# A change to a kernel

A Trainium2 kernel in Tile for eight cores. Each change is traced through the code before it is run; then its result is given, and at the end why.

## The inputs

From the reference program:

~~~python
D_MODEL = 1024
BATCH = 1
SEQ = 256
DEPTH = 2
N_BRANCH = 4
D_BRANCH = 256
S5_GROUP = 16
S5_GROUPS = D_BRANCH // S5_GROUP
S5_STATE = 64
HEAD_DIM = 64
FOX_HEADS = D_BRANCH // HEAD_DIM
SB_HEADS = D_BRANCH // HEAD_DIM
Q_BLOCK = 128
CONV_WIDTH = 31
D_FF = 2816
N_EXPERTS = 8
TOP_K = 2
D_FF_EXPERT = 2816
N_DENSE = (DEPTH + 1) // 2
N_MOE = DEPTH // 2
EPS = 1e-6
N_S5_IN = D_BRANCH
N_FOX_QKV = 3 * D_BRANCH
N_FOX_F = FOX_HEADS
N_CONV_IN = 2 * D_BRANCH
N_SB_QKV = 3 * D_BRANCH
N_GATES = N_BRANCH * D_MODEL
D_PROJ = N_S5_IN + N_FOX_QKV + N_FOX_F + N_CONV_IN + N_SB_QKV + N_GATES
SPLIT_POINTS = [N_S5_IN,
                N_S5_IN + N_FOX_QKV,
                N_S5_IN + N_FOX_QKV + N_FOX_F,
                N_S5_IN + N_FOX_QKV + N_FOX_F + N_CONV_IN,
                N_S5_IN + N_FOX_QKV + N_FOX_F + N_CONV_IN + N_SB_QKV]
kernel_name = "hybrid_s5_fox_conformer_stickbreak_moe"
~~~

The reference program's inputs, by name, type and shape, before any split over the cores:

~~~text
x: bfloat16 [1, 256, 1024]
g_mix: bfloat16 [2, 1024]
w_in: bfloat16 [2, 1024, 6404]
b_forget: bfloat16 [2, 4]
fox_q_gain: bfloat16 [2, 64]
fox_k_gain: bfloat16 [2, 64]
sb_q_gain: bfloat16 [2, 64]
sb_k_gain: bfloat16 [2, 64]
s5_lam_re: bfloat16 [2, 16, 64]
s5_lam_im: bfloat16 [2, 16, 64]
s5_log_dt: bfloat16 [2, 16]
s5_b_re: bfloat16 [2, 16, 64, 16]
s5_b_im: bfloat16 [2, 16, 64, 16]
s5_c_re: bfloat16 [2, 16, 16, 64]
s5_c_im: bfloat16 [2, 16, 16, 64]
s5_d: bfloat16 [2, 256]
s5_w_glu: bfloat16 [2, 256, 256]
conv_w: bfloat16 [2, 31, 256]
conv_b: bfloat16 [2, 256]
conv_ln_g: bfloat16 [2, 256]
conv_ln_b: bfloat16 [2, 256]
w_branch: bfloat16 [2, 4, 256, 1024]
w_out: bfloat16 [2, 1024, 1024]
g_ffn: bfloat16 [2, 1024]
ffn_w1: bfloat16 [1, 1024, 2816]
ffn_w3: bfloat16 [1, 1024, 2816]
ffn_w2: bfloat16 [1, 2816, 1024]
router_w: bfloat16 [1, 1024, 8]
router_b: bfloat16 [1, 8]
moe_w1: bfloat16 [1, 8, 1024, 2816]
moe_w3: bfloat16 [1, 8, 1024, 2816]
moe_w2: bfloat16 [1, 8, 2816, 1024]
~~~

## The kernel

This version passes the check below. Parts that the changes do not touch are left out, as marked.

~~~python
import math
import numpy as np
from concourse import mybir
import concourse.bass as bass
F32 = mybir.dt.float32
F16 = mybir.dt.float16
BF = mybir.dt.bfloat16
AF = mybir.ActivationFunctionType
OP = mybir.AluOpType
AX = mybir.AxisListType
C8 = ("core_a", "core_b", "hbm")
RG = [list(range(8))]
EPS = 1e-6
NEG = -1e30
MAGIC = 12582912.0
TWO_PI = 6.283185307179586
GELU_C = 0.7978845608028654
def input_shard_spec():
    return {
        "w_branch": (None, None, None, C8),
        "w_out": (None, None, C8),
        "ffn_w1": (None, None, C8),
        "ffn_w3": (None, None, C8),
        "ffn_w2": (None, None, C8),
        "moe_w1": (None, C8, None, None),
        "moe_w3": (None, C8, None, None),
        "moe_w2": (None, C8, None, None),
        "b_forget": (None, ("core_a", "core_b")),
        "s5_lam_re": (None, C8, None),
        "s5_lam_im": (None, C8, None),
        "s5_log_dt": (None, C8),
        "s5_b_re": (None, C8, None, None),
        "s5_b_im": (None, C8, None, None),
        "s5_c_re": (None, C8, None, None),
        "s5_c_im": (None, C8, None, None),
        "s5_d": (None, C8),
        "conv_w": (None, None, C8),
        "conv_b": (None, C8),
    }
class AP_:
    def __init__(self, ap):
        self.ap = ap
    def __getitem__(self, i):
        return self.ap[i]
def kernel(tc, ins, outs):
    nc = tc.nc
    ins = {k: v[:] for k, v in ins.items()}
    V, S, P, T = nc.vector, nc.scalar, nc.gpsimd, nc.tensor
    pid = nc.partition_id()
    head = pid // 2
    vpid = (pid % 2) * 128
    CAP = 96
    import contextlib
    with contextlib.ExitStack() as st:
        const = st.enter_context(tc.sbuf_pool(name="const", bufs=1))
        wts = st.enter_context(tc.sbuf_pool(name="wts", bufs=1))
        act = st.enter_context(tc.sbuf_pool(name="act", bufs=1))
        tmp = st.enter_context(tc.sbuf_pool(name="tmp", bufs=2))
        psum = st.enter_context(tc.psum_pool(name="psum", bufs=7))
        psw = st.enter_context(tc.psum_pool(name="psw", bufs=1))
        def ps(shape, dt=F32):
            full = psum.tile([128, 2048 // mybir.dt.size(dt)], dt, name="ps", tag="ps")
            n = 1
            for s in shape[1:]:
                n *= s
            ap = full[0:shape[0], 0:n]
            if len(shape) == 3:
                ap = ap.rearrange("p (a b) -> p a b", a=shape[1])
            if len(shape) == 4:
                ap = ap.rearrange("p (a b c) -> p a b c", a=shape[1], b=shape[2])
            return ap
        TAGS = {"f1": ([128, 256], F32, 6), "f2": ([128, 2, 256], F32, 2), "h1": ([128, 256], F16, 5), "h2": ([128, 2, 256], F16, 8)}
        def tr(shape, dt=F32, tag=None, bufs=None):
            n = 1
            for x in shape[1:]:
                n *= x
            if n in (256, 512) and tag not in ("mse", "RB") and dt in (F32, F16, BF):
                key = ("f" if dt == F32 else "h") + str(n // 256)
                full = tmp.tile([128, n], dt, name=key, tag=key, bufs=TAGS[key][2])
                ap = full[0:shape[0], :]
                if len(shape) == 3:
                    ap = ap.rearrange("p (a b) -> p a b", a=shape[1])
                return AP_(ap)
            return tmp.tile(shape, dt, name=tag or "tr", tag=tag or ("tr%s_%s" % ("x".join(map(str, shape[1:])), mybir.dt.size(dt))), **({"bufs": bufs} if bufs else {}))
        wsrc = const.tile([128, 512], F16, name="wsrc")
        nc.vector.memset(wsrc[:], 0.0)
        wdst = psw.tile([128, 512], F32, name="wdst")
        def warm(n):
            for _ in range(n):
                T.matmul(wdst[:], wsrc[:, 0:128], wsrc[:], start=True, stop=True)
        class Bulk:
            ahead = 2.7
            def __init__(self):
                self.hist, self.queue = [], []
            def cost(self, ap):
                n = 2
                for x in ap.shape:
                    n *= x
                return max(n / 336e3 * (1 if ap.shape[-1] >= 256 else 2), 0.02)
            def dma_start(self, **kw):
                d = nc.sync.dma_start(**kw)
                t = 0.0
                for e, c in reversed(self.hist):
                    t += c
                    if t > self.ahead:
                        self.after(d, e)
                        break
                self.hist.append((d, self.cost(kw["out"])))
                return d
            def after(self, d, e):
                tc.add_manual_dep(d.ins, e.ins.name, mybir.DependencyInfo(mybir.DependencyClass.Sync, mybir.DependencyReason.DATA), reason="pace")
            def pump(self, n, gate=None):
                for kw in self.queue[:n]:
                    d = self.dma_start(**kw)
                    if gate is not None:
                        self.after(d, gate)
                        gate = None
                del self.queue[:n]
        class Later:
            def dma_start(self, **kw):
                bulk.queue.append(kw)
        bulk = Bulk()
        later = Later()
        st.enter_context(tc.manual_schedule(engines={mybir.EngineType.Activation, mybir.EngineType.PE, mybir.EngineType.DVE, mybir.EngineType.Pool, mybir.EngineType.SP}))
        xtok = act.tile([128, 2, 1024], BF, name="xtok", tag="xk")
        for j in range(2):
            nc.sync.dma_start(out=xtok[:, j, :], in_=ins["x"][0, 128 * j:128 * (j + 1), :])
        S.preload_act_table_set("exp_and_others")
        ones = const.tile([128, 128], F32, name="ones")
        V.memset(ones[:], 1.0)
        ident = const.tile([128, 128], F32, name="ident")
        P.affine_select(out=ident[:], in_=ones[:], pattern=[[-1, 128]], compare_op=OP.is_equal, fill=0.0, base=0, channel_multiplier=1)
        identb = const.tile([128, 128], BF, name="identb")
        V.tensor_copy(identb[:], ident[:])
        rowsA = const.tile([16, 128], BF, name="rowsA")
        S.dma_start(out=rowsA[:], in_=ins["g_mix"].rearrange("l (k p) -> (l k) p", p=128))
        rowsB = const.tile([16, 128], BF, name="rowsB")
        V.memset(rowsB[:], 0.0)
        cvn = const.tile([32, 2, 32], BF, name="cvn")
        V.memset(cvn[:], 0.0)
        bfg = const.tile([128, 2], BF, name="bfg")
        tabnp = np.zeros((8, 16), np.float32)
        for c in range(8):
            tabnp[c, 0] = 128.0 * (c % 2)
            tabnp[c, 8 + c] = 1.0
        tab = nc.inline_tensor(tabnp, name="percore")
        pc = const.tile([128, 16], F32, name="pc")
        rowsL = const.tile([4, 128], BF, name="rowsL")
        ldt = const.tile([128, 2], BF, name="ldt")
        P.dma_start(out=rowsL[0:2, :], in_=ins["s5_lam_re"].rearrange("l g p -> l (g p)"))
        P.dma_start(out=rowsL[2:4, :], in_=ins["s5_lam_im"].rearrange("l g p -> l (g p)"))
        for j in range(2):
            S.dma_start(out=ldt[64 * j:64 * j + 64, :], in_=ins["s5_log_dt"].rearrange("l j -> j l")[j:j + 1, :].to_broadcast([64, 2]), allow_slow_non_contiguous=True)
        S.dma_start(out=cvn[0:31, :, :], in_=ins["conv_w"].rearrange("l t c -> t l c"))
        bnat = const.tile([128, 2, 2, 16], BF, name="bnat")
        cnat = const.tile([32, 2, 2, 2, 64], BF, name="cnat")
        for a, nm in ((0, "s5_b_re"), (1, "s5_b_im")):
            P.dma_start(out=bnat[:, a, :, :], in_=ins[nm].rearrange("l j p h -> (j p) l h"))
        tvec = const.tile([128, 256], F32, name="tvec")
        BBN = [const.tile([128, 2, 32], F32, name="bbn%d" % l) for l in range(2)]
        for l in range(2):
            P.memset(BBN[l][:], 0.0)
        P.iota(tvec[:], pattern=[[1, 256]], base=0, channel_multiplier=0, allow_small_or_imprecise_dtypes=True)
        for a, nm in ((0, "s5_c_re"), (1, "s5_c_im")):
            src = ins[nm].rearrange("l j h p -> (j h) l p")
            for b in range(2):
                P.dma_start(out=cnat[:, a, :, b, :], in_=src)
        P.dma_start(out=rowsB[8:10, 0:32], in_=ins["s5_d"])
        P.dma_start(out=rowsB[10:12, 0:32], in_=ins["conv_b"])
        P.dma_start(out=bfg[96:97, :], in_=ins["b_forget"].rearrange("l h -> h l"), allow_slow_non_contiguous=True)
        P.dma_start(out=pc[:], in_=tab[bass.ds(pid, 1), :].to_broadcast([128, 16]))
        NMO = 12
        w1src = ins["moe_w1"][0, 0].rearrange("(k p) c -> p k c", p=128)
        w3src = ins["moe_w3"][0, 0].rearrange("(k p) c -> p k c", p=128)
        w2src = ins["moe_w2"][0, 0].rearrange("(k p) c -> p k c", p=128)
        mw1, mw3, mw2 = [], [], []
        def load_up(f, tiles=None, eng=later):
            for i, (lst, src) in enumerate(((mw1, w1src), (mw3, w3src))):
                if tiles is None:
                    t = wts.tile([128, 8, 256], BF, name="mo", tag="mo", bufs=NMO)[:]
                else:
                    t = tiles[i]
                for hk in range(2):
                    eng.dma_start(out=t[:, 4 * hk:4 * hk + 4, :], in_=src[:, 4 * hk:4 * hk + 4, 256 * f:256 * f + 256])
                lst.append(t)
        class Mixed:
            def __init__(self, eng):
                self.eng, self.n, self.big = eng, 0, []
            def dma_start(self, **kw):
                self.eng.dma_start(**kw)
                self.n += 1
                if self.n % 2 == 0 and self.big:
                    self.eng.dma_start(**self.big.pop(0))
            def rest(self):
                for kw in self.big:
                    self.eng.dma_start(**kw)
        class Take:
            def __init__(self, lst):
                self.lst = lst
            def dma_start(self, **kw):
                self.lst.append(kw)
        def rows_c():
            rowsC_.append(const.tile([24, 128], BF, name="rowsC"))
            rowsC = rowsC_[0]
            nc.sync.dma_start(out=rowsC[0:16, :], in_=ins["g_ffn"].rearrange("l (k p) -> (l k) p", p=128))
            for i, nm in ((16, "conv_ln_g"), (20, "conv_ln_b")):
                for l in range(2):
                    nc.sync.dma_start(out=rowsC[i + 2 * l:i + 2 * l + 2, :], in_=ins[nm][l].rearrange("(r j p) -> j r p", j=2, p=16))
        rowsC_ = []
        def load_mix(l, eng):
            w = wts.tile([128, 8, 1024], BF, name="wp%d" % l, tag="A")
            src = ins["w_in"][l].rearrange("(k p) c -> p k c", p=128)
            def ld(dst, base, width):
                return eng.dma_start(out=w[:, :, dst:dst + width], in_=src[:, :, bass.ds(base, width)])
            ld(384, pid * 32, 32)
            ld(416, pid * 32 + 1028, 32)
            ld(448, pid * 32 + 1284, 32)
            eng.dma_start(out=w[:, :, 480:481], in_=src[:, :, bass.ds(head + 1024, 1)], allow_slow_non_contiguous=True)
            ld(0, head * 64 + 256, 64)
            ld(64, head * 64 + 1540, 64)
            ld(128, head * 64 + 512, 64)
            ld(192, head * 64 + 1796, 64)
            ld(256, head * 64 + 768, 64)
            ld(320, head * 64 + 2052, 64)
            if l == 0:
                rows_c()
            for n in range(4):
                for hk in (slice(0, 4), slice(4, 8)):
                    eng.dma_start(out=w[:, hk, 512 + 128 * n:640 + 128 * n], in_=src[:, hk, bass.ds(pid * 128 + 2308 + 1024 * n, 128)])
            return w
        def load_mix2(l, eng):
            wg = wts.tile([128, 2, 256], BF, name="wg%d" % l, tag="wg")
            wb = wts.tile([128, 4, 128], BF, name="wb%d" % l, tag="wb")
            for j in range(2):
                eng.dma_start(out=wg[:, j, :], in_=ins["s5_w_glu"][l].rearrange("(r j p) c -> j r p c", j=2, p=16)[j])
            for i, n in ((0, 0), (2, 2)):
                for j in range(2):
                    eng.dma_start(out=wb[:, i + j, :], in_=ins["w_branch"][l, n].rearrange("(r j p) c -> j r p c", j=2, p=16)[j])
            wa = wts.tile([128, 4, 128], BF, name="wa%d" % l, tag="wa")
            for a, n in ((0, 1), (1, 3)):
                eng.dma_start(out=wa[64 * a:64 * a + 64, :, :], in_=ins["w_branch"][l, n].rearrange("(h p) c -> p h c", p=64))
            wo = wts.tile([128, 8, 128], BF, name="wo%d" % l, tag="wo")
            for hk in (slice(0, 4), slice(4, 8)):
                eng.dma_start(out=wo[:, hk, :], in_=ins["w_out"][l].rearrange("(k p) c -> p k c", p=128)[:, hk])
            wgp = wts.tile([128, 2, 2, 128], BF, name="wgp%d" % l, tag="wgp")
            return (wg, wgp), wb, wa, wo
        xown = act.tile([128, 2, 128], BF, name="xown")
        nc.sync.dma_start(out=xown[:], in_=ins["x"][0].rearrange("(j p) d -> p j d", p=128)[:, :, bass.ds(pid * 128, 128)])
        W0 = load_mix(0, bulk)
        mixed = Mixed(bulk)
        load_up(0, eng=Take(mixed.big))
        M0 = load_mix2(0, mixed)
        mixed.rest()
        fw = wts.tile([128, 8704], BF, name="fw", tag="B")
# ... lines 255 to 264 left out
        rwb = const.tile([128, 8, 9], BF, name="rwb")
        bulk.dma_start(out=rwb[:, :, 0:8], in_=ins["router_w"][0].rearrange("(k p) e -> p k e", p=128))
        load_up(1)
        rbb = const.tile([128, 9], BF, name="rbb")
# ... lines 269 to 272 left out
        GA = const.tile([128, 16], F32, name="GA")
        V.tensor_copy(GA[:], gp)
        xs = act.tile([128, 256], F32, name="xs0", tag="xs", bufs=2)
        XH = act.tile([128, 8, 256], F16, name="xh0", tag="xtA")
        XL = act.tile([128, 8, 256], F16, name="xl0", tag="mgaA")
        ssq = const.tile([128, 2], F32, name="ssq")
        junk = act.tile([128, 1024], BF, name="junk", tag="x2b")
        mhalf = const.tile([128, 2], F32, name="mhalf")
        V.memset(mhalf[:], -0.5)
        GL = const.tile([128, 4], F32, name="GL")
# ... lines 283 to 292 left out
        def xhs(ks):
            for k in ks:
                V.tensor_scalar(XH[:, k, :], pts[k // 4][:, k % 4, :], GA[:, k:k + 1], None, OP.mult)
        def xls(ks):
            for k in ks:
                V.scalar_tensor_tensor(XL[:, k, :], pts[k // 4][:, k % 4, :], GA[:, k:k + 1], XH[:, k, :], OP.mult, OP.subtract)
        rs0 = const.tile([128, 2], F32, name="rs0")
        V.tensor_copy(GL[:], gpb0)
        lre, lim = GL[:, 0:2], GL[:, 2:4]
        dt = const.tile([128, 2], F32, name="dt")
        S.activation(dt[:], ldt[:], AF.Exp)
        mag = const.tile([128, 2], F32, name="mag")
        ph = const.tile([128, 2], F32, name="ph")
        t0 = const.tile([128, 12, 2], F32, name="t0")
# ... lines 307 to 311 left out
        phn = const.tile([128, 2], F32, name="phn")
# ... lines 313 to 315 left out
        CT = const.tile([128, 2, 256], F16, name="CT")
        ST = const.tile([128, 2, 2, 256], F16, name="ST")
        CS1 = const.tile([128, 2, 2], F32, name="CS1")
        SC = 6.283185
        pms = [ps([128, 256]), ps([128, 256])]
        RB0 = tr([128, 256], F16, tag="RB")
        mone = const.tile([128, 1], F32, name="mone")
        V.memset(mone[:], -1.0)
        def kcoef(l, V=V, fill=()):
            fill = list(fill)
            def nxt():
                if fill:
                    fill.pop(0)()
            L = slice(l, l + 1)
# ... lines 330 to 351 left out
        hpi = const.tile([128, 1], F32, name="hpi")
        V.memset(hpi[:], 1.5707963)
        ys_ = []
        ca = const.tile([128, 2], F32, name="ca")
        def angle(l):
            y = tr([128, 256], tag="angy")
            n1 = tr([128, 256], tag="angn")
            ys_.append(y)
            return (lambda: V.tensor_scalar(y[:], tvec[:], ph[:, l:l + 1], None, OP.mult),
                    lambda: V.tensor_scalar(n1[:], y[:], MAGIC, None, OP.add),
                    lambda: V.scalar_tensor_tensor(y[:], n1[:], MAGIC, y[:], OP.subtract, OP.subtract))
        def small_trig(l):
            y = ys_[l]
            S.activation(CS1[:, 1, l:l + 1], y[:, 1:2], AF.Sin, scale=-SC)
            S.activation(ca[:, l:l + 1], y[:, 1:2], AF.Abs)
            S.activation(CS1[:, 0, l:l + 1], ca[:, l:l + 1], AF.Sin, scale=-SC, bias=hpi[:])
        def big_trig(l):
            y = ys_[l]
            S.activation(ST[:, l, 0, :], y[:], AF.Sin, scale=-SC)
            S.activation(ST[:, l, 1, :], y[:], AF.Sin, scale=SC)
            S.activation(y[:], y[:], AF.Abs)
            S.activation(CT[:, l, :], y[:], AF.Sin, scale=-SC, bias=hpi[:])
# ... lines 374 to 392 left out
        GC = const.tile([128, 24], F32, name="GC")
        bm = const.tile([128, 32], F32, name="bm")
# ... lines 395 to 398 left out
        onesb = const.tile([128, 128], BF, name="onesb")
        P.memset(onesb[:], 1.0)
        identh = const.tile([128, 128], F16, name="identh")
        P.tensor_copy(identh[:], ident[:])
        blk = const.tile([128, 128], F32, name="blk")
# ... lines 404 to 406 left out
        epsc = const.tile([128, 4], F32, name="epsc")
        P.memset(epsc[:, 0:1], EPS)
        P.memset(epsc[:, 1:2], 1.0)
        rel = const.tile([128, 256], F32, name="rel")
        P.iota(rel[:], pattern=[[1, 256]], base=0, channel_multiplier=-1, allow_small_or_imprecise_dtypes=True)
        i4 = const.tile([128, 32], F32, name="i4")
        for g in range(4):
            P.tensor_copy(i4[32 * g:32 * g + 32, :], ident[0:32, 0:32])
        BB, CC, CW, DD = [], [], [], []
        def s5_consts(l):
            s5_a(l)
            s5_b(l)
            s5_d(l)
        SB = {}
        def s5_a(l, then=None):
# ... lines 422 to 430 left out
            bt = const.tile([32, 2, 128], F16, name="bt%d" % l)
# ... lines 432 to 445 left out
        def s5_d(l):
            dd = const.tile([32, 32], F16, name="dd%d" % l)
            P.tensor_scalar(dd[:], ident[0:32, 0:32], GB[0:32, 8 + l:9 + l], 0.0, OP.mult, OP.add)
            DD.append(dd)
        def s5_b(l):
            pcx, pw = SB[l]
            ct = const.tile([128, 2, 32], F16, name="ct%d" % l)
# ... lines 453 to 455 left out
            wc = const.tile([128, 8], F32, name="wc%d" % l)
# ... lines 457 to 461 left out
            cw = const.tile([128, 8, 32], F16, name="cw%d" % l)
            P.tensor_tensor(cw[:], i4[:].unsqueeze(1).to_broadcast([128, 8, 32]), wc[:].unsqueeze(2).to_broadcast([128, 8, 32]), OP.mult)
            CW.append(cw)
        onesln = const.tile([128, 1], F16, name="onesln")
        P.memset(onesln[:], 1.0 / 256)
        oneslnb = const.tile([128, 1], BF, name="oneslnb")
        P.memset(oneslnb[:], 1.0 / 256)
        mfox = const.tile([128, 256], BF, name="mfox")
        msb = const.tile([128, 256], BF, name="msb")
        P.tensor_scalar(mfox[:], rel[:], pc[:, 0:1], NEG, OP.is_gt, OP.mult)
        P.tensor_scalar(msb[:], rel[:], pc[:, 0:1], NEG, OP.is_ge, OP.mult)
        bfn = const.tile([128, 2], F32, name="bfn")
        V.memset(bfn[64:96, :], 0.0)
        V.tensor_copy(bfn[96:97, :], bfg[96:97, :])
        GB = const.tile([128, 16], F32, name="GB")
        rw = const.tile([128, 8, 18], F16, name="rw")
        tri = const.tile([128, 128], F16, name="tri")
        iot = const.tile([128, CAP], F16, name="iot")
        def late_consts():
            kcoef(1, P)
            P.affine_select(out=tri[:], in_=ones[:], pattern=[[1, 128]], compare_op=OP.is_gt, fill=0.0, base=0, channel_multiplier=-1)
            P.iota(iot[:], pattern=[[1, CAP]], base=0, channel_multiplier=0, allow_small_or_imprecise_dtypes=True)
        def rw_consts():
            sel = tr([128, 8, 9], tag="sel", bufs=1)
# ... lines 486 to 495 left out
            diag = act.tile([128, 8, 128], F16, name="diag", tag="xn")
# ... lines 497 to 500 left out
        def scale_ffn():
            for k in range(8):
                V.tensor_scalar(fr1[:, k, :], fw1[:, k, :], GC[:, k:k + 1], None, OP.mult)
            for k in range(7):
                V.tensor_scalar(fr3[:, k, :], fw3[:, k, :], GC[:, k:k + 1], None, OP.mult)
        def scale_ffn2():
            for k in range(7, 8):
                V.tensor_scalar(fr3[:, k, :], fw3[:, k, :], GC[:, k:k + 1], None, OP.mult)
        def buf(shape, name, tag, dt=F16):
            return act.tile(shape, dt, name=name, tag=tag)
        G1 = [buf([128, 4, 256], "g1_%d" % l, "g1_%d" % l) for l in range(2)]
        YAG = [buf([128, 8, 128], "yag%d" % l, "yag%d" % l) for l in range(2)]
# ... lines 513 to 516 left out
        def bcast(cc, out_ap, in_ap, pattern, sem=None, a2a=False):
            if sem is None:
                sem = cc.sems[sem_i[0]]
                sem_i[0] += 1
            return sem, cc.remote_dma_broadcast_einops(out_ap, in_ap, remote_sem=sem, **({"rearrange": pattern} if a2a else {"repeat": pattern}))
        def allgather(cc, o, i, pattern="R p f -> S p R f", a2a=False):
            sem, n = bcast(cc, o, i, pattern, a2a=a2a)
            cc.wait_inc(sem, n, acquire=[o])
        def root(pq, scale, half=F32):
            ln = tr([128, 256], tag="lnt")
            S.activation(ln[:], pq, AF.Ln, scale=scale, bias=epsc[:, 0:1])
            mse = tr([128, 256], tag="mse")
            V.tensor_scalar(mse[:], pq, scale, EPS, OP.mult, OP.add)
            RB = tr([128, 256], half, tag="RB")
            S.activation(RB[:], ln[:], AF.Exp, scale=-0.5)
            return mse, RB
        def root0():
            warm(3)
            for i, q in ((0, rs0), (1, ssq)):
                for j in range(2):
                    T.matmul(pms[i][:, 128 * j:128 * j + 128], q[:, j:j + 1].to_broadcast([128, 128]), ident[:], start=True, stop=True)
            V.tensor_copy(RB0[:], pms[0])
            o_ = tr([128, 256], tag="mse")
            S.copy(o_[:], pms[1])
            return o_, RB0
        def early_consts():
            gpbc = ps([128, 40], BF)
            gpb = gpbc[:, 0:16]
            T.transpose(gpb, rowsB[:], identb[0:16, 0:16])
            V.tensor_copy(GB[:], gpb)
            V.tensor_scalar(GB[:, 4:6], GB[:, 4:6], 0.125, None, OP.mult)
            gpc = gpbc[:, 16:40]
            T.transpose(gpc, rowsC_[0][:], identb[0:24, 0:24])
            S.copy(GC[:], gpc)
        def sumsq(XT, then=None):
            x2 = act.tile([128, 8, 256], BF, name="x2", tag="x2b")
            V.tensor_tensor(x2[:, 0:5, :], XT[:, 0:5, :], XT[:, 0:5, :], OP.mult)
            S.activation(x2[:, 5:8, :], XT[:, 5:8, :], AF.Square)
            if then:
                then()
            pq = ps([128, 256])
            for k in range(8):
                T.matmul(pq, onesb[:], x2[:, k, :], start=(k == 0), stop=(k == 7))
            return pq
        def scale_high(l, W):
            WH = wts.tile([128, 8, 256], F16, name="wh%d" % l, tag="wh")
            for k in range(8):
                S.activation(WH[:, k, :], W[:, k, 0:256], AF.Copy, scale=GA[:, 8 * l + k:8 * l + k + 1])
            return WH
        def scale_mix(l, W, WH):
            Wf = W[:].bitcast(F16)
            WL = wts.tile([128, 8, 256], F16, name="wl%d" % l, tag="wl")
            for k in range(8):
                g = GA[:, 8 * l + k:8 * l + k + 1]
                V.tensor_scalar(Wf[:, k, 384:481], W[:, k, 384:481], g, None, OP.mult)
            def low(ks):
                for k in ks:
                    g = GA[:, 8 * l + k:8 * l + k + 1]
                    V.scalar_tensor_tensor(WL[:, k, :], W[:, k, 0:256], g, WH[:, k, :], OP.mult, OP.subtract)
            return Wf, WH, WL, low
        def mixer(cc, l, xs, X, Wn, Wv, qkt, pqs, M2, ex, fills, hook):
# ... lines 578 to 581 left out
            def toks(Xq, k, a):
                return Xq[:, k, :] if a else Xq[:, k, own]
            def proj_qk(a, i):
                Wq, Xq = qkt[i]
                for k in range(8):
                    T.matmul(qk[a], Wq[:, k, 128 * a:128 * a + 128], toks(Xq, k, a), start=(i == 0 and k == 0), stop=(i == 1 and k == 7))
# ... lines 588 to 591 left out
            XN = act.tile([128, 8, 256], F16, name="xn%d" % l, tag="xn")
# ... lines 593 to 607 left out
            XS = XN if l else X
            def xn(hs):
                for h in hs:
                    P.tensor_tensor(XN[:, 2 * h:2 * h + 2, :], XS[:, 2 * h:2 * h + 2, :], RB[:].unsqueeze(1).to_broadcast([128, 2, 256]), OP.mult)
# ... lines 612 to 656 left out
            def norm(a):
                s1 = tr([128, 256], tag="s1")[:, 0:128 * (a + 1)]
                V.scalar_tensor_tensor(s1[:], mse[:] if a else mse[:, own], EPS, pbk[a], OP.mult, OP.add)
                S.activation(s1[:], s1[:], AF.Ln)
                S.activation(s1[:], s1[:], AF.Exp, scale=-0.5)
                nrm[a] = s1
# ... lines 663 to 666 left out
            def scan(a):
                V.tensor_tensor_scan(w[:, a, :], mag[:, l:l + 1].to_broadcast([128, 256]), m1[:, a, :], 0.0, OP.mult, OP.add)
# ... lines 669 to 672 left out
            e1 = act.tile([32, 2, 256], F16, name="e1_%d" % l, tag="e1", bufs=1)
# ... lines 674 to 692 left out
            QQ = tr([128, 128], tag="QQ")
            V.scalar_tensor_tensor(QQ[:], qk[0], GB[:, 4 + l:5 + l], nrm[0][:], OP.mult, OP.mult)
            KK = tr([128, 256], tag="KK")
# ... lines 696 to 723 left out
            def pvm(i):
                j, k = i // 8, i % 8
                T.matmul(pv[:, j, :], XN[:, k, 128 * j:128 * j + 128], Wv[:, k, 256:384], start=(k == 0), stop=(k == 7))
# ... lines 727 to 739 left out
            vt = act.tile([128, 2, 128], F16, name="vt%d" % l, tag="vt")
# ... lines 741 to 752 left out
            tg = act.tile([128, 4, 256], F16, name="tg%d" % l, tag="tg")
            pgs = [None, None]
            def gate(n, ks=(0, 8)):
                if n % 2 == 0 and ks[0] == 0:
                    pgs[n // 2] = ps([128, 2, 256])
                for k in range(*ks):
                    T.matmul(pgs[n // 2][:, n % 2, :], Wv[:, k, 512 + 128 * n:640 + 128 * n], XN[:, k, :], start=(k == 0), stop=(k == 7))
# ... lines 760 to 764 left out
            R = tr([128, 257], tag="R", bufs=1)
# ... lines 766 to 806 left out
            ya = act.tile([128, 128], F16, name="ya%d" % l, tag="ya", bufs=1)
# ... lines 808 to 835 left out
            pd4 = act.tile([128, 4, 256], F16, name="pd4_%d" % l, tag="pd4")
# ... lines 837 to 851 left out
            mg = act.tile([128, 256], F16, name="mg%d" % l, tag="mg", bufs=1)
# ... lines 853 to 863 left out
        def exch_x(cc, px, sc, xs, nm, XT, fill, hook):
            x2 = act.tile([128, 256], F32, name="xs" + nm, tag="xs", bufs=2)
            xh = act.tile([128, 256], F16, name="xh" + nm, tag="xh", bufs=1)
# ... lines 867 to 883 left out
        def hook0(at, d):
            if at == "ya":
                bulk.pump(4, d)
            if at == "gates":
                L1["W"] = load_mix(1, later)
            if at == "mg":
                bulk.pump(4, d)
            if at == "x":
                bulk.pump(9, d)
        xs1 = mixer(cc, 0, xs, XH, W0, W0, [(W0, XH), (W0, XL)], root0, M0, (mga0, XTm0), (scale_ffn, lambda: (scale_ffn2(), s5_a(1))), hook0)
        W1 = L1["W"]
        mixed = Mixed(later)
        for f in range(2, 6):
            load_up(f, eng=Take(mixed.big))
        M1 = load_mix2(1, mixed)
        mixed.rest()
        def fill_f():
            L1['s'] = scale_mix(1, W1, L1['wh'])
        XT1 = XTm0
        hid = act.tile([128, 3, 256], F16, name="hid")
        FN = (128, 128, 96)
        sent = []
        def ffn_mm(j, a, ks=range(8)):
            n = FN[j]
            for k in ks:
                T.matmul(pab_[j][a][0:n, :], (fr1, fr3)[a][:, k, 128 * j:128 * j + n], XT1[:, k, :], start=(k == 0), stop=(k == 7))
        pab_ = [[ps([128, 256]) for _ in range(2)] for _ in range(3)]
        ffn_mm(0, 0, range(6))
        x2 = act.tile([128, 8, 256], BF, name="x2", tag="x2b")
        V.tensor_tensor(x2[:, 0:5, :], XT1[:, 0:5, :], XT1[:, 0:5, :], OP.mult)
        S.activation(x2[:, 5:8, :], XT1[:, 5:8, :], AF.Square)
        s5_b(1)
        s5_d(1)
        pss1 = ps([128, 2])
        for j in range(2):
            for k in range(8):
                T.matmul(pss1[:, j:j + 1], x2[:, k, 128 * j:128 * j + 128], onesb[:, 0:1], start=(k == 0), stop=(k == 7))
        rt1 = tr([128, 2], tag="rtok3")
        V.tensor_scalar(rt1[:], pss1, 1.0 / 1024, EPS, OP.mult, OP.add)
        rh1 = tr([128, 2], F16, tag="rh1")
        P.tensor_tensor(rh1[:], rt1[:], mhalf[:], OP.pow)
        ffn_mm(0, 0, range(6, 8))
        ffn_mm(0, 1)
        prb = ps([128, 256])
        for j in range(2):
            T.matmul(prb[:, 128 * j:128 * j + 128], rh1[:, j:j + 1].to_broadcast([128, 128]), identh[:], start=True, stop=True)
        RB = tr([128, 256], F16, tag="RB")
        V.tensor_copy(RB[:], prb)
        ffn_mm(1, 0)
        ffn_mm(1, 1)
        ffn_mm(2, 0)
        ffn_mm(2, 1)
        warm(6)
        for j in range(3):
            n = FN[j]
            ab = tr([128, 2, 256], F16, tag="ab")
            ta = tr([128, 256], F16, tag="ta")
            V.tensor_tensor(ab[0:n, 0, :], pab_[j][0][0:n, :], RB[0:n, :], OP.mult)
            S.activation(ta[0:n], ab[0:n, 0, :], AF.Tanh, scale=0.5)
            V.tensor_tensor(ab[0:n, 1, :], pab_[j][1][0:n, :], RB[0:n, :], OP.mult)
            V.scalar_tensor_tensor(ta[0:n], ta[0:n], 1.0, ab[0:n, 0, :], OP.add, OP.mult)
            d = V.tensor_tensor(hid[0:n, j, :], ta[0:n], ab[0:n, 1, :], OP.mult)
            sent.append(bcast(cc, hga[0:n, j], hid[0:n, j, :], "R p f -> S p R f"))
        L1['wh'] = scale_high(1, W1)
        bulk.pump(4, d)
        px = ps([128, 256])
        i = 0
        for j in range(3):
            if j == 2:
                fill_f()
            cc.wait_inc(sent[j][0], sent[j][1], acquire=[hga[0:FN[j], j]])
            for r in range(8):
                T.matmul(px, fw2[0:FN[j], r, j, :], hga[0:FN[j], j, r, :], start=(i == 0), stop=(i == 23))
                i += 1
        Wf1, WH1, WL1, low1 = L1["s"]
        xs2 = exch_x(cc, px, 0.5, xs1, "f", XTf, lambda: low1(range(5)), lambda at, d: bulk.pump(18, d))
        wB = wts.tile([128, 8704], BF, name="wB", tag="B")
        for f in range(2):
            load_up(6 + f, [wB[:, 4096 * f + 2048 * i:4096 * f + 2048 * i + 2048].rearrange("p (k c) -> p k c", k=8) for i in range(2)])
        hmx = act.tile([128, 3 * 8 * 256], F16, name="hmx", tag="hga")
        hm = hmx[:, 0:22 * CAP].rearrange("p (f c) -> p f c", f=22)
        def load_w2(n):
            for i in range(n):
                c, f = len(mw2) // 6, 4 * (len(mw2) % 6)
                if len(mw2) == 0:
                    t = act.tile([128, 4, 512], BF, name="w2a", tag="xtA")[:]
                elif len(mw2) == 1:
                    t = act.tile([128, 4, 512], BF, name="w2b", tag="mgaA")[:]
                elif len(mw2) == 2:
                    t = hmx[:, 4096:6144].bitcast(BF).rearrange("p (f c) -> p f c", f=4)
                else:
                    t = wts.tile([128, 4, 512], BF, name="mo", tag="mo", bufs=NMO)[:]
                for hk in range(0, min(4, 22 - f), 2):
                    later.dma_start(out=t[:, hk:hk + 2, :], in_=w2src[:, f + hk:f + hk + 2, 512 * c:512 * c + 512])
                mw2.append(t)
        def hook1(at, d):
            if at == "conv":
                bulk.pump(8, d)
            if at == "ya":
                bulk.pump(5, d)
            if at == "gates":
                wA = wts.tile([128, 8192], BF, name="wA", tag="A")
                for f in range(2):
                    load_up(8 + f, [wA[:, 4096 * f + 2048 * i:4096 * f + 2048 * i + 2048].rearrange("p (k c) -> p k c", k=8) for i in range(2)])
                load_up(10, [wts.tile([128, 8, 256], BF, name="up10%d" % i, tag=t)[:] for i, t in enumerate(("wh", "wl"))])
                load_w2(3)
            if at == "mg":
                bulk.pump(3, d)
            if at == "x":
                bulk.pump(3, d)
                for i in range(8):
                    bulk.ahead += 0.4
                    bulk.pump(1)
                bulk.pump(99)
        xs3 = mixer(cc, 1, xs2, XTf, Wf1, W1, [(WH1, XTf), (WL1, XTf)], lambda: root(sumsq(XTf, lambda: low1(range(5, 8))), 1.0 / 1024, F16), M1, (mga1, XTm1), (rw_consts, None), hook1)
        load_w2(9)
        bulk.pump(99)
        XT3 = XTm1
        diag = L1["diag"]
        xk3 = act.tile([128, 2, 1024], F16, name="xk3", tag="xk")
        def turned(i):
            pt = ps([128, 4, 128])
            for k in range(4):
                kk = 4 * (i % 2) + k
                T.matmul(pt[:, k, :], XT3[:, kk, 128 * (i // 2):128 * (i // 2) + 128], diag[:, kk, :], start=True, stop=True)
            return pt.rearrange("p k c -> p (k c)")
        def put3(eng, i, pt, a, b):
            eng(xk3[:, i // 2, 512 * (i % 2) + a:512 * (i % 2) + b], pt[:, a:b])
        pt0 = turned(0)
        pt2 = turned(2)
        x2 = act.tile([128, 8, 256], BF, name="x2", tag="x2b")
        V.tensor_tensor(x2[:, 0:5, :], XT3[:, 0:5, :], XT3[:, 0:5, :], OP.mult)
        S.activation(x2[:, 5:8, :], XT3[:, 5:8, :], AF.Square)
        pl = ps([128, 2, 18])
        def logits(j):
            for k in range(8):
                T.matmul(pl[:, j, :], XT3[:, k, 128 * j:128 * j + 128], rw[:, k, :], start=(k == 0), stop=(k == 7))
        logits(0)
        pss = ps([128, 2])
        for i in range(16):
            T.matmul(pss[:, i // 8:i // 8 + 1], x2[:, i % 8, 128 * (i // 8):128 * (i // 8) + 128], onesb[:, 0:1], start=(i % 8 == 0), stop=(i % 8 == 7))
        logits(1)
        pt1 = turned(1)
        pt3 = turned(3)
        warm(3)
        put3(S.copy, 0, pt0, 0, 512)
        put3(V.tensor_copy, 2, pt2, 0, 512)
        rtok = tr([128, 2], tag="rtok3")
        V.tensor_scalar(rtok[:], pss, 1.0 / 1024, EPS, OP.mult, OP.add)
        lo = tr([128, 2, 9], tag="lo")
        V.tensor_copy(lo[:], pl[:, :, 9:18])
        lg0 = tr([128, 2, 9], tag="lg0")
        V.tensor_tensor(lg0[:], pl[:, :, 0:9], lo[:], OP.add)
        S.activation(rtok[:], rtok[:], AF.Ln)
        S.activation(rtok[:], rtok[:], AF.Exp, scale=-0.5)
        put3(S.copy, 1, pt1, 0, 512)
        put3(S.copy, 3, pt3, 0, 512)
        lg = tr([128, 2, 9], tag="lg")
        m8 = tr([128, 2, 8], tag="m8")
        for j in range(2):
            V.scalar_tensor_tensor(lg[:, j, :], lg0[:, j, :], rtok[:, j:j + 1], rbb[:], OP.mult, OP.add)
        for j in range(2):
            V.max(m8[:, j, :], lg[:, j, 0:8])
        l1 = tr([128, 6, 2], tag="l1")
        mask = act.tile([128, 2], F16, name="mask")
        V.tensor_tensor(mask[:], lg[:, :, 8], m8[:, :, 1], OP.is_ge)
        rm = act.tile([128, 2], F32, name="rm")
        V.tensor_tensor(rm[:], rtok[:], mask[:], OP.mult)
        ppos = ps([128, 2])
        T.matmul(ppos, tri[:], mask[:], start=True, stop=False)
        T.matmul(ppos[:, 1:2], onesb[:], mask[:, 0:1], start=False, stop=True)
        pcnt = ps([128, 1])
        for j in range(2):
            T.matmul(pcnt, onesb[:], mask[:, j:j + 1], start=(j == 0), stop=(j == 1))
        warm(2)
        cnt = act.tile([1, 1], mybir.dt.int32, name="cnt")
        pos = act.tile([128, 2], F32, name="pos")
        V.tensor_copy(pos[:], ppos)
        Sr = act.tile([128, 2, CAP], F16, name="Sr")
        for j in range(2):
            V.tensor_scalar(Sr[:, j, :], iot[:], pos[:, j:j + 1], rm[:, j:j + 1], OP.is_equal, OP.mult)
        hg = act.tile([128, 8, CAP], F16, name="hg")
        def gather():
            for kk in range(2):
                pg = ps([128, 4, CAP])
                for k in range(4):
                    for j in range(2):
                        T.matmul(pg[:, k, :], xk3[:, j, 128 * (4 * kk + k):128 * (4 * kk + k) + 128], Sr[:, j, :], start=(j == 0), stop=(j == 1))
                (S.copy if kk else V.tensor_copy)(hg[:, 4 * kk:4 * kk + 4, :], pg)
        gather()
        V.tensor_copy(cnt[:], pcnt[0:1, :])
        V.tensor_tensor(l1[:, 1, :], lg[:, :, 8], m8[:, :, 0], OP.subtract)
        V.tensor_tensor(l1[:, 4, :], m8[:, :, 1], m8[:, :, 0], OP.subtract)
        S.preload_act_table_set("exp_and_others")
        S.activation(l1[:, 1, :], l1[:, 1, :], AF.Exp)
        S.activation(l1[:, 4, :], l1[:, 4, :], AF.Exp)
        V.tensor_scalar(l1[:, 4, :], l1[:, 4, :], 1.0, None, OP.add)
        V.reciprocal(l1[:, 4, :], l1[:, 4, :])
        V.tensor_tensor(l1[:, 1, :], l1[:, 1, :], l1[:, 4, :], OP.mult)
        wcomb = act.tile([128, 2], F32, name="wcomb")
        V.scalar_tensor_tensor(wcomb[:], l1[:, 1, :], 0.5, mask[:], OP.mult, OP.mult)
        Sw = act.tile([128, 2, CAP], F16, name="Sw")
        SwT = act.tile([CAP, 2, 128], F16, name="SwT")
        def up(f, ws):
            pab = ps([128, 2, 2, CAP])
            for a, wsrc in enumerate(ws):
                for i in range(2):
                    for k in range(8):
                        T.matmul(pab[:, a, i, :], wsrc[:, k, 128 * i:128 * i + 128], hg[:, k, :], start=(k == 0), stop=(k == 7))
            ta = tr([128, 2, CAP], F16, tag="tam")
            S.activation(ta[:], pab[:, 0], AF.Tanh, scale=0.5)
            V.scalar_tensor_tensor(ta[:], ta[:], 1.0, pab[:, 0], OP.add, OP.mult)
            V.tensor_tensor(hm[:, 2 * f:2 * f + 2, :], ta[:], pab[:, 1], OP.mult)
        for f in range(11):
            up(f, (mw1[f], mw3[f]))
            if f == 1:
                for j in range(2):
                    V.tensor_scalar(Sw[:, j, :], iot[:], pos[:, j:j + 1], wcomb[:, j:j + 1], OP.is_equal, OP.mult)
            if f == 3:
                pT = ps([CAP, 2, 128], F16)
                for j in range(2):
                    T.transpose(pT[:, j, :], Sw[:, j, :], identh[:])
                V.tensor_copy(SwT[:], pT)
                pxo = ps([128, 2, 128])
                for j in range(2):
                    T.transpose(pxo[:, j, :], xs3[:, 128 * j:128 * j + 128], ident[:])
                xo = tr([128, 2, 128], tag="xo")
                V.tensor_copy(xo[:], pxo)
        posp = act.tile([128, 2], F32, name="posp")
        V.tensor_copy(posp[:], pos[:])
        ysum = act.tile([CAP, 1024], F32, name="ysum", tag="xn")
        def more_tokens():
            V.tensor_scalar(posp[:], posp[:], float(CAP), None, OP.subtract)
            for j in range(2):
                V.tensor_scalar(Sr[:, j, :], iot[:], posp[:, j:j + 1], rm[:, j:j + 1], OP.is_equal, OP.mult)
                V.tensor_scalar(Sw[:, j, :], iot[:], posp[:, j:j + 1], wcomb[:, j:j + 1], OP.is_equal, OP.mult)
            gather()
            pT = ps([CAP, 2, 128], F16)
            for j in range(2):
                T.transpose(pT[:, j, :], Sw[:, j, :], identh[:])
            V.tensor_copy(SwT[:], pT)
            V.memset(ysum[:], 0.0)
            with tc.For_i(0, 2816, 256, iteration_sync="staggered") as fo:
                ws = []
                for src in (w1src, w3src):
                    t = wts.tile([128, 8, 256], BF, name="mo", tag="mo", bufs=NMO)
                    nc.sync.dma_start(out=t[:], in_=src[:, :, bass.ds(fo, 256)])
                    ws.append(t)
                t = wts.tile([128, 2, 1024], BF, name="mo", tag="mo", bufs=NMO)
                nc.sync.dma_start(out=t[:], in_=ins["moe_w2"][0, 0][bass.ds(fo, 256), :].rearrange("(k p) c -> p k c", p=128))
                pt2 = ps([CAP, 2, 256])
                for a in range(2):
                    for k in range(8):
                        T.matmul(pt2[:, a, :], hg[:, k, :], ws[a][:, k, :], start=(k == 0), stop=(k == 7))
                ta = tr([CAP, 256], F16, tag="tam2")
                S.activation(ta[:], pt2[:, 0, :], AF.Tanh, scale=0.5)
                V.scalar_tensor_tensor(ta[:], ta[:], 1.0, pt2[:, 0, :], OP.add, OP.mult)
                V.tensor_tensor(ta[:], ta[:], pt2[:, 1, :], OP.mult)
                pT2 = ps([128, 2, CAP], F16)
                for i in range(2):
                    T.transpose(pT2[:, i, :], ta[:, 128 * i:128 * i + 128], identh[0:CAP, 0:CAP])
                V.tensor_copy(hm[:, 0:2, :], pT2)
                for c in range(2):
                    pys = ps([CAP, 512])
                    for i in range(2):
                        T.matmul(pys, hm[:, i, :], t[:, i, 512 * c:512 * c + 512], start=(i == 0), stop=(i == 1))
                    y_ = ysum[:, 512 * c:512 * c + 512]
                    V.tensor_tensor(y_, pys, y_, OP.add)
            V.tensor_copy(yg[:], ysum[:])
            for c in range(2):
                for j in range(2):
                    po2 = ps([128, 512])
                    T.matmul(po2, SwT[:, j, :], yg[:, 512 * c:512 * c + 512], start=True, stop=True)
                    o = yo[:, j, 4 * c:4 * c + 4, :].rearrange("p a b -> p (a b)")
                    V.tensor_tensor(o, po2, o, OP.add)
        yg = act.tile([CAP, 1024], F16, name="yg")
        yo = act.tile([128, 2, 8, 128], F16, name="yo", tag="x2b")
        yT = act.tile([128, 8, CAP], F16, name="yT", tag="xn")
        def down(acc, c, d, f):
            T.matmul(acc, mw2[6 * c + f // 4][:, f % 4, 128 * d:128 * d + 128], hm[:, f, :], start=(f == 0), stop=(f == 21))
        def done(acc, c, d):
            (V.tensor_copy if d % 2 else S.copy)(yT[:, 4 * c + d, :], acc)
        def turn(pt, c, d):
            T.transpose(pt[:, d, :], yT[:, 4 * c + d, :], identh[:])
        def keep(pt, c, d0, d1, eng):
            eng(yg[:, 512 * c + 128 * d0:512 * c + 128 * d1], pt[:, d0:d1, :].rearrange("p a b -> p (a b)"))
        def spread(po, c, d0, d1, o=0):
            for j in range(2):
                T.matmul(po[j][:, 128 * (d0 - o):128 * (d1 - o)], SwT[:, j, :], yg[:, 512 * c + 128 * d0:512 * c + 128 * d1], start=True, stop=True)
        def put(po, c, d0, d1, o=0):
            for j in range(2):
                (V.tensor_copy if j else S.copy)(yo[:, j, 4 * c + d0:4 * c + d1, :].rearrange("p a b -> p (a b)"), po[j][:, 128 * (d0 - o):128 * (d1 - o)])
        first = [ps([128, CAP]) for d in range(2)]
        for f0, f1 in ((0, 18), (18, 22)):
            for d in range(2):
                for f in range(f0, f1):
                    down(first[d], 0, d, f)
                if f1 == 22:
                    done(first[d], 0, d)
        for d in range(2, 4):
            acc = ps([128, CAP])
            for f in range(22):
                down(acc, 0, d, f)
            done(acc, 0, d)
        accs = [ps([128, CAP]) for d in range(4)]
        for f in range(11):
            for d in range(4):
                down(accs[d], 1, d, f)
            if f == 3:
                pt = ps([CAP, 4, 128], F16)
                for d in range(4):
                    turn(pt, 0, d)
                keep(pt, 0, 0, 2, S.copy)
                keep(pt, 0, 2, 4, V.tensor_copy)
            if f == 8:
                po = [ps([128, 512]) for j in range(2)]
                spread(po, 0, 0, 4)
                put(po, 0, 0, 4)
        pt = ps([CAP, 4, 128], F16)
        po = [ps([128, 256]) for j in range(2)]
        for d in range(4):
            for f in range(11, 22):
                down(accs[d], 1, d, f)
            done(accs[d], 1, d)
            if d:
                turn(pt, 1, d - 1)
                keep(pt, 1, d - 1, d, S.copy if d % 2 == 0 else V.tensor_copy)
        spread(po, 1, 0, 2)
        turn(pt, 1, 3)
        keep(pt, 1, 3, 4, V.tensor_copy)
        po3 = [ps([128, 256]) for j in range(2)]
        spread(po3, 1, 2, 3, 2)
        put(po, 1, 0, 2)
        spread(po3, 1, 3, 4, 2)
        put(po3, 1, 2, 4, 2)
        load = nc.values_load(cnt[0:1, 0:1], min_val=0, max_val=256)
        with tc.If(load > CAP):
            with tc.For_i(CAP, load, CAP):
                more_tokens()
        got, fin = [], []
        for j in range(2):
            got.append(bcast(cc, yr[:, j], yo[:, j], "R p S f -> S p R f", a2a=True))
        ob = act.tile([128, 2, 128], BF, name="ob")
        warm(4)
        for j in range(2):
            cc.wait_inc(*got[j], acquire=[yr[:, j]])
            pfin = ps([128, 128])
            for r in range(8):
                T.matmul(pfin, identh[:], yr[:, j, r], start=(r == 0), stop=(r == 7))
            V.tensor_tensor(ob[:, j], pfin, xo[:, j], OP.add)
            fin.append(bcast(cc, og[:, j], ob[:, j], "R p f -> S p R f"))
        for j in range(2):
            cc.wait_inc(*fin[j], acquire=[og[:, j]])
            nc.sync.dma_start(out=outs[0][0, 128 * j:128 * j + 128, :], in_=og[:, j].rearrange("p r f -> p (r f)"))
~~~

## The check

Each version is built for the chip and then run in the instruction-level simulator with its race detector on. The run must end, and the outputs must be finite and agree with the reference within bounds. A version can fail by a data race, a semaphore race, a deadlock, NaN or inf, wrong values, a read of memory that it has not written, or a refusal by the build. The simulator fills memory that was never written with NaN and refuses most reads of bytes that still belong to an earlier tile. Tile gives a tile its slot at its first write; tiles of one tag take their slots in the order in which the code first writes them, while other ready work may be reordered; a deadlock over slots is found when the kernel is built. The race detector takes semaphore waits and drains, with what follows from them, as order. Queue order serves between TensorE's matmuls and transposes, except in the row-tile case below; on another engine it does not order a compute instruction's write after an earlier compute instruction's read, whatever the distance. It also counts as data races, when nothing orders them, two engines on one PSUM bank and 32-partition quadrant, reads included; two matmuls from different row tiles of one tiling mode into one bank and quadrant; and two Pool instructions in which different Q7 cores both read or both write the same 16 partitions, the cores being counted from each operand's start partition. A wait on an engine's compute instruction covers its earlier compute instructions. Most reads of SBUF or PSUM bytes last written under another tensor's name are refused, padding included.

## Change 1, to the kernel above

~~~diff
--- before.py
+++ after.py
@@ -1094,7 +1094,7 @@
             S.activation(ta[:], pab[:, 0], AF.Tanh, scale=0.5)
             V.scalar_tensor_tensor(ta[:], ta[:], 1.0, pab[:, 0], OP.add, OP.mult)
             V.tensor_tensor(hm[:, 2 * f:2 * f + 2, :], ta[:], pab[:, 1], OP.mult)
-        for f in range(11):
+        for f in range(8):
             up(f, (mw1[f], mw3[f]))
             if f == 1:
                 for j in range(2):
@@ -1186,7 +1186,7 @@
                 down(acc, 0, d, f)
             done(acc, 0, d)
         accs = [ps([128, CAP]) for d in range(4)]
-        for f in range(11):
+        for f in range(8):
             for d in range(4):
                 down(accs[d], 1, d, f)
             if f == 3:
@@ -1202,7 +1202,7 @@
         pt = ps([CAP, 4, 128], F16)
         po = [ps([128, 256]) for j in range(2)]
         for d in range(4):
-            for f in range(11, 22):
+            for f in range(8, 22):
                 down(accs[d], 1, d, f)
             done(accs[d], 1, d)
             if d:
~~~

### Trace

1. The hunks.
   - Hunk 1: `for f in range(11)` around `up` becomes `range(8)`. It touches `hm` (a view of `hmx`, act tag "hga"), `mw1`/`mw3`, one "ps" bank per trip, and the side work at `f == 1` and `f == 3`.
   - Hunk 2: the first `accs` loop becomes `range(8)`. It touches the four accumulators `accs`, the side work at `f == 3` and `f == 8`, and so `pt`, `po`, `yg` and `yo`.
   - Hunk 3: the second half becomes `range(8, 22)`. It touches the same `accs`, `mw2` and `hm`.

2. Hunks 2 and 3 as an accumulation split. `down` sets `start=(f == 0), stop=(f == 21)`. Each `accs[d]` gets f = 0..7 and then f = 8..21, which is 22 matmuls with f = 0 first and f = 21 last. The index `mw2[6 * c + f // 4]` with c = 1 runs from 6 to 11, and 3 + 9 = 12 tiles exist. Each `accs[d]` is a separate "ps" tile, and `ps` allocates a full 2 KiB bank. The Trainium skill's PSUM page says that a `first_mm` clears the bits of one bank on the written quadrants, so the four groups do not disturb each other. The sum is complete, and this part closes.

3. Does the side work in the first `accs` loop survive? At `f == 3` the loop still runs: `pt` is made, four `turn(pt, 0, d)` run, and both `keep` calls fill `yg[:, 0:512]`. The condition `if f == 8:` is tested for f = 0..7 only, so it never holds. What goes with it is `po = [ps([128, 512]) ...]`, `spread(po, 0, 0, 4)` and `put(po, 0, 0, 4)`. `po` is bound again below by `po = [ps([128, 256]) for j in range(2)]`, so no name is missing.

4. What did the lost `put` write? With c = 0, d0 = 0, d1 = 4 it wrote `yo[:, j, 0:4, :]` for j = 0 and 1. The remaining calls are `put(po, 1, 0, 2)` for blocks 4..5 and `put(po3, 1, 2, 4, 2)` for blocks 6..7. `more_tokens` adds to `yo` in place, under an `If`, so it would read blocks 0..3 as well and is no first writer. Then `bcast(cc, yr[:, j], yo[:, j], ...)` reads all eight blocks. `yo` carries tag "x2b", whose earlier tile `x2` was written by V and S. Blocks 0..3 are therefore read while still holding bytes of another tile.

5. Hunk 1, the loop by hand. `up` writes `hm[:, 2 * f:2 * f + 2, :]`. Trip f = 0 writes rows 0..1, f = 3 rows 6..7, and f = 7 rows 14..15. Rows 16..21 were the work of f = 8, 9 and 10. In `hmx` columns, with CAP = 96, rows 16..21 are columns 1536 to 2111.

6. Does any other writer cover columns 1536..2111 of `hmx`? The third `load_w2` tile is `hmx[:, 4096:6144]`, which lies beyond. `more_tokens` writes `hm[:, 0:2, :]`, and only later. No printed line clears `hmx`. The tag "hga" was used before by the receive buffer `hga`; its definition is left out, but the tag name and the size 3*8*256 agree with its use as `hga[..., j, r, :]`. Whether those bytes are old `hga` data or never written, they were not written under `hmx`.

7. Who reads them first? The `first` block runs `(0, 18)` for d = 0, so `down(first[0], 0, 0, 16)` takes `hm[:, 16, :]` as its moving operand, columns 1536..1631. This is the seventeenth matmul of the first group, it is unconditional, and it comes before `done` and any `yo` read.

8. The side work in hunk 1: `f == 1` (`Sw`) and `f == 3` (`SwT`, `xo`) still run inside eight trips, so those closes hold.

9. Slots and deadlock. `mw1[8..10]` and `mw3[8..10]` are now loaded and never read; they lie in `wA`, "wh" and "wl", which no printed later tile needs. The "mo" tag holds f = 0..5 in 12 slots, all read by f ≤ 7, so the nine `load_w2` tiles still get slots. PSUM demand only falls: two `po` banks fewer. No new wait arises, and the `bcast`/`wait_inc` pairs keep their counts.

10. Races. Removing V and S writers adds no unordered pair; the remaining PE reads of rows 0..15 still follow V's writes through Tile's dependencies.

11. Weighing. Two faults are certain on every schedule: `hm` rows 16..21 and `yo` blocks 0..3 are read without a write under their own tiles. The `hm` read is met first, in the `first` accumulators. Both are reads of memory not written or belonging to an earlier tile, so wrong values would not be reached. The forecast is that the run stops at the matmul reading `hm[:, 16, :]`.

Verdict before the run: it reads memory that it has not written, or goes out of bounds (chance of passing: 2 in 100).

### Result

The version read memory that it had not written, or went out of bounds.

~~~text
concourse.bass_interp.WorkerFailure: Worker process crashed during simulation: 1 (exit code 1), 2 (exit code 1), 3 (exit code 1), 4 (exit code 1), 5 (exit code 1), 6 (exit code 1), 7 (exit code 1), 8 (exit code 1)
Worker 1 raised RuntimeError: Attempt to read data for sbuf tensor hmx_1128 (id: 175) accessed memory that's potentially conflicting with
- hga_416 (line 510, id: 86)
(The other workers' errors are in this exception's `raised`, and on stderr.)
~~~

## Trying a fix

Steps 5 to 7 found it: `hmx_1128` (id 175) is read where `hm` rows 16..21 still belong to `hga_416` (line 510, id 86), so `up` needs 11 trips. Steps 3 and 4 found the second fault: the lost `f == 8` work must move to a trip that runs.

~~~diff
--- before.py
+++ after.py
@@ -1095,5 +1095,5 @@
             V.scalar_tensor_tensor(ta[:], ta[:], 1.0, pab[:, 0], OP.add, OP.mult)
             V.tensor_tensor(hm[:, 2 * f:2 * f + 2, :], ta[:], pab[:, 1], OP.mult)
-        for f in range(8):
+        for f in range(11):
             up(f, (mw1[f], mw3[f]))
             if f == 1:
@@ -1196,5 +1196,5 @@
                 keep(pt, 0, 0, 2, S.copy)
                 keep(pt, 0, 2, 4, V.tensor_copy)
-            if f == 8:
+            if f == 7:
                 po = [ps([128, 512]) for j in range(2)]
                 spread(po, 0, 0, 4)
~~~

Eleven trips write all 22 rows of `hm`, and `f == 7` writes `yo` blocks 0..3 before the sends. The split at 8 stays, with f = 0..21 in order for each accumulator. Four `accs`, one `pt` and two `po` fill exactly the 7 banks, allocated in the same order as in the passing kernel. The `keep` calls still precede `spread`, so no new wait cycle is expected and the remaining risk is small. Chance of passing: 96 in 100.

The patched version passed the check.

The run confirms that the two edits together pass; neither was tested alone, so `if f == 7:` as a cure for `yo` rests on the code, and it was not run on a chip. The patch cures the fault and adds no ordering. It gives up hunk 1 and keeps the split at 8. The `yo` work could also stand directly after the shortened `accs` loop.

## Why change 1 failed

The deciding rule is the check's own: most reads of bytes last written under another tensor's name are refused, as this one was. Before the change, `for f in range(11):` around `up` wrote every `hm` block that `down` reads, and the `accs` loop reached `f == 8`, so `put(po, 0, 0, 4)` filled its part of `yo`.

A chip would be harmed (not run): by the code, `w2` would multiply leftover `hga` values in place of six hidden blocks, 768 of 2816 units.

The trace in hindsight. The forecast was right. Step 7 decided it, with the block count of step 5 and the search for other writers in step 6.

Step 9 is false in "two `po` banks fewer": three trips of `up` went as well, each with one `pab` tile, so five "ps" tiles fewer are taken. Its conclusion that demand falls stands.

Step 6 inferred the `hga` tile from its tag name and size, since its definition is left out; the message settles that doubt.

The second fault, found in steps 3 and 4, was not reached by the failing run, and no run shows it alone. The patched version does not have it: its `accs` loop still ends at f = 7, and `if f == 7:` is met on that last trip.

To carry over. When a loop bound over a tile's producer is shortened, compare the blocks written with the blocks that the consumer loops still read, and check that the work under every `if f == n` inside the shortened loop is still reached, or moved, where something later needs it.
